# A change to a kernel

A Trainium2 kernel in Tile. Each change is traced through the code before it is run; then its result is given, and at the end why.

## The inputs

From the reference program:

~~~python
D_MODEL = 1024
BATCH = 1
SEQ = 256
DEPTH = 1
CHUNK = 64
CONV_K = 4
GDN_HEADS = D_MODEL // 128
GDN_DK = 128
GDN_DV = 128
GDN_QK = GDN_HEADS * GDN_DK
GDN_V = GDN_HEADS * GDN_DV
GDN_CONV_CH = 2 * GDN_QK + GDN_V
SSD_P = 64
SSD_HEADS = D_MODEL // SSD_P
SSD_G = 2
SSD_N = 128
SSD_INNER = SSD_HEADS * SSD_P
SSD_BC = SSD_G * SSD_N
SSD_CONV_CH = SSD_INNER + 2 * SSD_BC
MIX_WIDTH = GDN_V + SSD_INNER
IN_WIDTH = GDN_CONV_CH + GDN_V + 2 * GDN_HEADS + SSD_INNER + SSD_CONV_CH + SSD_HEADS
N_EXPERTS = 32
TOP_K = 4
D_FF = D_MODEL
SWIGLU_ALPHA = 1.702
SWIGLU_LIMIT = 7.0
EXPERT_BLOCK = 128
EPS = 1e-6
kernel_name = "hybrid_gdn_ssd_moe_adaln_block"
_first_inputs = setup_inputs
_narrow_inputs = setup_inputs
~~~

The reference program's inputs, by name, type and shape:

~~~text
x: float32 [1, 256, 1024]
c: float32 [1, 1024]
ada_w: float32 [1, 1024, 6144]
ada_b: float32 [1, 6144]
norm1_g: float32 [1, 1024]
norm2_g: float32 [1, 1024]
w_in: float32 [1, 1024, 6688]
gdn_conv_w: float32 [1, 4, 3072]
gdn_a_log: float32 [1, 8]
gdn_dt_bias: float32 [1, 8]
gdn_norm_g: float32 [1, 128]
ssd_conv_w: float32 [1, 4, 1536]
ssd_conv_b: float32 [1, 1536]
ssd_a_log: float32 [1, 16]
ssd_dt_bias: float32 [1, 16]
ssd_d: float32 [1, 16]
ssd_norm_g: float32 [1, 1024]
w_out: float32 [1, 2048, 1024]
router_w: float32 [1, 1024, 32]
router_b: float32 [1, 32]
moe_w_gu: float32 [1, 32, 1024, 2048]
moe_b_gu: float32 [1, 32, 2048]
moe_w_down: float32 [1, 32, 1024, 1024]
moe_b_down: float32 [1, 32, 1024]
final_g: float32 [1024]
~~~

## The kernel

This version passes the check below. Parts that the changes do not touch are left out, as marked.

~~~python
from contextlib import ExitStack
import concourse.bass as bass
import concourse.tile as tile
from concourse import mybir
from concourse._compat import with_exitstack
import concourse._compat as _compat
def _warn_once_fixed(msg, *args, **kwargs):
    pass
_compat.warn_once_per_call_stack = _warn_once_fixed
_compat.log.warn_once_per_call_stack = _warn_once_fixed
try:
    import concourse.bass as _b
    _b.log.warn_once_per_call_stack = _warn_once_fixed
except Exception:
    pass
FT = mybir.dt.float32
I32 = mybir.dt.int32
BF = mybir.dt.bfloat16
FR = mybir.dt.float32r
AF = mybir.ActivationFunctionType
OP = mybir.AluOpType
PSUM = bass.MemoryType.PSUM
AX = mybir.AxisListType
D = 1024
KT = D // 128
SEQ = 256
NH = 8
NS = 16
NE = 32
EPS = 1e-6
CAP = 64
RING = 5
RING2 = 12
@with_exitstack
def trunk_kernel(ctx: ExitStack, tc: tile.TileContext, x, c, ada_w, ada_b, norm1_g, norm2_g, w_in,
# ... lines 36 to 39 left out
    V, S, T, G = nc.vector, nc.scalar, nc.tensor, nc.gpsimd
    dbg = dbg or {}
    def dump(name, ap):
        if name in dbg:
            nc.gpsimd.dma_start(dbg[name], ap)
    const = ctx.enter_context(tc.tile_pool(name="const", bufs=1))
    ring = ctx.enter_context(tc.tile_pool(name="ring", bufs=RING))
    front = ExitStack()
    gd = front.enter_context(tc.tile_pool(name="gdn", bufs=1))
    fr = front.enter_context(tc.tile_pool(name="front", bufs=1))
    ps = front.enter_context(tc.tile_pool(name="psum", bufs=1, space=PSUM))
    def load(src, shape, pool=ring, rows=128):
        w = pool.tile([128, 2048], FT, name="w", tag="w")
        n = 1
        for s in shape:
            n *= s
        v = w[:, :n]
        if len(shape) == 2:
            v = v.rearrange("p (a b) -> p a b", a=shape[0])
        nc.sync.dma_start(v[:rows], src)
        return v
    def pmm():
        return ps.tile([128, 512], FT, name="mm", tag="mm", bufs=2)
    def pg():
        return ps.tile([128, 512], FT, name="g", tag="g", bufs=4)
    def piv():
        return ps.tile([128, 2, 512], FT, name="iv", tag="iv", bufs=1)
    def ts(t):
        return slice(t * 128, t * 128 + 128)
    crows = const.tile([8, 128], FT)
    nc.sync.dma_start(crows, c.rearrange("o (a p) -> (o a) p", p=128))
    ROW = {}
    def load_rows(tile_, col0, queue, what):
        r = 0
        for name, ap, n in what:
            queue.dma_start(tile_[r:r + n], ap.rearrange("o (a p) -> (o a) p", p=128))
            ROW[name] = col0 + r
            r += n
    rows = const.tile([56, 128], FT)
    load_rows(rows, 0, nc.sync, (("n1", norm1_g, 8), ("ab", ada_b, 48)))
    xt = const.tile([128, 2, D], FT)
    nc.scalar.dma_start(xt, x.rearrange("b (t p) d -> p (b t) d", p=128))
    ada_src = ada_w.rearrange("o (k p) n -> p (o k) n", p=128)
    win_src = w_in.rearrange("o (k p) n -> p (o k) n", p=128)
    wout_src = w_out.rearrange("o (k p) n -> p (o k) n", p=128)
    scratch = fr.tile([128, 2048], FT, name="scratch", tag="xT")
    taken = [0]
    def tmp(n, dt=FT):
        taken[0] += n
        v = scratch[:, taken[0] - n:taken[0]]
        return v if dt is FT else v.bitcast(dt)
    ji = tmp(128, I32)
    G.iota(ji, pattern=[[1, 128]], base=0, channel_multiplier=-1)
# ... lines 93 to 96 left out
    rows2 = const.tile([48, 128], FT)
    load_rows(rows2, 64, nc.gpsimd, (("n2", norm2_g, 8), ("scb", ssd_conv_b, 12), ("sng", ssd_norm_g, 8),
                                     ("gng", gdn_norm_g, 1), ("fg", final_g.rearrange("(o d) -> o d", o=1), 8)))
    wbd = const.tile([128, KT, 32], FT)
    nc.gpsimd.dma_start(wbd[:, :, 0:16], w_in[:, :, 4096:4112].rearrange("o (k p) n -> p (o k) n", p=128))
    nc.gpsimd.dma_start(wbd[:, :, 16:32], w_in[:, :, 6672:6688].rearrange("o (k p) n -> p (o k) n", p=128))
    prow = const.tile([1, 96], FT)
    r0 = 0
    PR = {}
# ... lines 106 to 114 left out
    rw = const.tile([128, KT, NE], FT)
    nc.gpsimd.dma_start(rw, router_w.rearrange("o (k p) e -> p (o k) e", p=128))
    ident = const.tile([128, 128], FT)
    V.tensor_scalar(ident, ji, 0.0, None, op0=OP.is_equal)
    incl = const.tile([128, 128], FT)
    V.tensor_scalar(incl, ji, 0.0, None, op0=OP.is_ge)
    after = const.tile([128, 128], FT)
    V.tensor_scalar(after, ji, 0.0, None, op0=OP.is_lt)
    before = const.tile([128, 128], FT)
    V.tensor_scalar(before, ji, 0.0, None, op0=OP.is_gt)
    ones = const.tile([128, 128], FT)
    V.memset(ones, 1.0)
    half = const.tile([128, 2, 128], FT)
# ... lines 128 to 130 left out
    colc = const.tile([128, 4], FT)
# ... lines 132 to 135 left out
    quarter = const.tile([128, 128], FT)
# ... lines 137 to 140 left out
    V.tensor_scalar(s64, pcol_i, 63, None, op0=OP.bitwise_and)
    x64 = tmp(64, I32)
    V.tensor_tensor(x64, l64, s64, op=OP.bitwise_xor)
    l64f = const.tile([128, 64], FT)
# ... lines 145 to 149 left out
    incl64 = const.tile([128, 64], FT)
    V.tensor_tensor(incl64, l64f, s64f, op=OP.is_ge)
    id64 = const.tile([128, 64], FT)
    V.tensor_tensor(id64, l64f, s64f, op=OP.is_equal)
    lt64 = tmp(64)
    V.tensor_tensor(lt64, l64f, s64f, op=OP.is_lt)
    after_b = const.tile([128, 128], FT)
# ... lines 157 to 161 left out
    for b in (1, 2, 4, 8, 16, 32):
        V.tensor_scalar(lvl, x64f, float(b), None, op0=OP.is_ge)
        m = const.tile([128, 64], FT, name=f"mls{b}")
        V.scalar_tensor_tensor(m, x64f, float(2 * b), lvl, op0=OP.is_lt, op1=OP.mult)
        mls[b] = m
        if b == 1:
            m1sl = const.tile([128, 64], FT)
            V.tensor_tensor(m1sl, m, incl64, op=OP.mult)
        V.tensor_tensor(m, m, lt64, op=OP.mult)
    def rsqrt(v, shape, pool, name):
        y = pool.tile(shape, FT, name=name + "y")
        t = pool.tile(shape, FT, name=name + "t")
        yi = y.bitcast(I32)
        V.tensor_scalar(yi, v.bitcast(I32), 1, None, op0=OP.logical_shift_right)
        V.tensor_scalar(yi, yi, -1.0, float(0x5F3759DF), op0=OP.mult, op1=OP.add)
        for it in range(3):
            V.tensor_tensor(t, y, y, op=OP.mult)
            V.scalar_tensor_tensor(t, t, -0.5, v, op0=OP.mult, op1=OP.mult)
            V.scalar_tensor_tensor(y, t, 1.5, y, op0=OP.add, op1=OP.mult)
        return y
    cact = const.tile([128, KT], FT)
    cth = const.tile([128, KT], FT)
# ... lines 184 to 187 left out
    V.tensor_scalar(cact, cact, 0.5, None, op0=OP.mult)
    cols = const.tile([128, 128], FT)
    def to_cols(r, n, c0):
        p = pg()
        T.transpose(p[:, :n], r[:n], ident[:n, :n])
        V.tensor_copy(cols[:, c0:c0 + n], p[:, :n])
    to_cols(rows, 56, 0)
    def col(name, n):
        return cols[:, ROW[name]:ROW[name] + n]
    def row_bcast(p, r, n, start):
        src, r = (rows2[:37], r - 64) if r >= 64 else (rows[:56], r)
        m = src.shape[0]
        for i in range(n):
            T.matmul(p[:, ts(i)], ident[:m, r + i:r + i + 1].to_broadcast([m, 128]), src,
                     start=start, stop=start or i == n - 1)
    A1 = const.tile([128, KT], FT)
    sh1 = const.tile([128, KT], FT)
    A2 = const.tile([128, KT], FT)
    sh2 = const.tile([128, KT], FT)
    g1b = const.tile([128, D], FT)
    g2b = const.tile([128, D], FT)
    units, issued, done, oacc = [], [0], [0], []
    class Job:
        def __init__(self, unit, i):
            self.unit, self.i = unit, i
        def split(self):
            u, i = self.unit, self.i
            w = u.half(i)
            self.wh = fr.tile([128, 1024], FR, name="wh", bufs=2)
            S.activation(u.shaped(self.wh), w, AF.Copy)
            self.wl = fr.tile([128, 1024], FR, name="wl", bufs=2)
# ... lines 219 to 222 left out
            if i:
                u.w = None
                issue(u.n + 1 + RING)
        def mm(self, part):
            self.unit.mm(self, part)
        def post(self):
            self.unit.post(self)
    class Win:
        def __init__(self, c0, *use):
            self.c0, self.use = c0, use
            self.jobs = [Job(self, i) for i in range(2)]
        def load(self):
            self.w = load(win_src[:, :, self.c0:self.c0 + 256], [KT, 256])
        def half(self, i):
            return self.w[:, :, ts(i)]
        def shaped(self, v):
            return v.rearrange("p (k m) -> p k m", k=KT)
        def mm(self, job, part):
            wh, wl = self.shaped(job.wh), self.shaped(job.wl)
            if part == 0:
                job.p = pmm()[:, :SEQ]
            for k in range(part * KT // 2, (part + 1) * KT // 2):
                for j, (a, b) in enumerate(((wh, 0), (wh, 1), (wl, 0))):
                    T.matmul(job.p, a[:, k], hs[:, b, k], start=(k == 0 and j == 0), stop=(k == KT - 1 and j == 2))
        def post(self, job):
            self.use[job.i](job.p)
    class Ada:
        def __init__(self, c0, finish):
            self.c0, self.finish = c0, finish
            self.jobs = []
        def load(self):
            self.w = load(ada_src[:, :, self.c0:self.c0 + 256], [KT, 256])
        def run(self, tensor=True):
            a = self.a = fr.tile([128, 256], FT, name="adas", bufs=2)
# ... lines 257 to 270 left out
            issue(self.n + 1 + RING)
    def ada_cols(u, dst):
        p = pg()
        for i in range(2):
            T.matmul(p[:, i:i + 1], u.a[:, ts(i)], u.over[:, 0:1], start=True, stop=True)
        V.tensor_tensor(dst, p[:, 0:2], col("ab", 48)[:, u.c0 // 128:u.c0 // 128 + 2], op=OP.add)
    def ada_rows(u, dst):
        p = pg()
        T.matmul(p[:, :256], u.over, u.a, start=True, stop=False)
        row_bcast(p, ROW["ab"] + u.c0 // 128, 2, False)
        S.activation(dst, p[:, :256], AF.Copy)
    class Wout:
        def __init__(self, nn, kp):
            self.nn, self.kp = nn, kp
            self.jobs = [Job(self, i) for i in range(2)]
        def load(self):
            self.w = load(wout_src[:, 4 * self.kp:4 * self.kp + 4, self.nn * 512:self.nn * 512 + 512], [4, 512])
        def half(self, i):
            return self.w[:, 2 * i:2 * i + 2]
        def shaped(self, v):
            return v.rearrange("p (k m) -> p k m", k=2)
        def mm(self, job, part):
            wh, wl = self.shaped(job.wh), self.shaped(job.wl)
            k = 4 * self.kp + 2 * job.i + part
# ... lines 295 to 305 left out
        def post(self, job):
            if self.kp == 3 and job.i == 1:
                residual(self.nn)
    def issue(n):
        while issued[0] < min(n, len(units)):
            units[issued[0]].load()
            issued[0] += 1
    def fill():
# ... lines 314 to 338 left out
        todo()
    def finish_ada(kind, c0, dst):
        u = Ada(c0, None)
        u.finish = lambda: kind(u, dst)
        return u
# ... lines 344 to 351 left out
    def conv(p, wc, bias, dst):
        acc = fr.tile([128, SEQ], FT, name="cacc", tag="cacc", bufs=2)
        S.activation(acc, p, AF.Identity, bias=(0.0 if bias is None else bias), scale=wc(3))
        for s in (1, 2, 3):
            V.scalar_tensor_tensor(acc[:, s:], p[:, :SEQ - s], wc(3 - s), acc[:, s:], op0=OP.mult, op1=OP.add)
        th = fr.tile([128, SEQ], FT, name="cth", bufs=2)
        S.activation(th, acc, AF.Tanh)
        if len(dst.shape) == 3:
            th, acc = (v.rearrange("p (c l) -> p c l", l=64) for v in (th, acc))
        V.scalar_tensor_tensor(dst, th, 1.0, acc, op0=OP.add, op1=OP.mult)
    def gate2(p, dst):
        th = fr.tile([128, SEQ], FT, name="cth", bufs=2)
        S.activation(th, p, AF.Tanh, scale=0.5)
        if len(dst.shape) == 3:
            th, p = (v.rearrange("p (c l) -> p c l", l=64) for v in (th, p))
        V.scalar_tensor_tensor(dst, th, 1.0, p, op0=OP.add, op1=OP.mult)
    held = {}
    def hold(key, make):
        if key not in held:
            held[key] = make()
        return held[key]
    def pair_tile(pr, name):
        return hold((pr, name), lambda: gd.tile([128, 4, 2, 64], FT, name=name, bufs=2))
    def gdn_win(pr, kind):
        base = {"kT": 1024, "qT": 0, "vT": 2048, "zp": 3072}[kind]
        def use(hp):
            ct = (base + 256 * pr) // 128 + hp
            def f(p):
                dst = pair_tile(pr, kind)[:, :, hp]
                if kind == "zp":
                    gate2(p, dst)
                else:
                    conv(p, lambda j: cwg[:, j * 24 + ct:j * 24 + ct + 1], None, dst)
            return f
        return Win(base + 256 * pr, use(0), use(1))
    def ssd_win(c0, dst):
        def use(i):
            ct = (c0 - 5136) // 128 + i
            return lambda p: conv(p, lambda j: cws[:, j * 12 + ct:j * 12 + ct + 1], cbs[:, ct:ct + 1], dst(i))
        return Win(c0, use(0), use(1))
    def ssd_gate(qd):
        def use(i):
            return lambda p: gate2(p, hold(("zs", qd), lambda: gd.tile(
                [128, 2, SEQ], FT, name=f"zs{qd}", tag=("zp", "vT", "kT", "qT")[qd], bufs=2))[:, i])
        return Win(4112 + 256 * qd, use(0), use(1))
    def xT_(i):
        return hold("xT", lambda: fr.tile([128, 8, SEQ], FT, name="xT", tag="xT"))[:, i]
    BC = fr.tile([128, 4, SEQ], FT, name="BC")
# ... lines 400 to 414 left out
    y16 = fr.tile([128, 2, 2, D], FT, name="xhT", tag="y16")
    xh = y16[:, 0]
    hT = y16[:, 1].rearrange("p t d -> p (t d)").rearrange("p (k m) -> p k m", k=KT)
    ss1 = const.tile([128, 2], FT)
# ... lines 419 to 425 left out
    hs = fr.tile([128, 2, KT, SEQ], FR, name="hs", tag="h16")
# ... lines 427 to 446 left out
    cwg = const.tile([128, 96], FT)
# ... lines 448 to 450 left out
    cws = const.tile([128, 48], FT)
# ... lines 452 to 454 left out
    cbs = const.tile([128, 12], FT)
    V.tensor_scalar(cbs, col("scb", 12), 0.5, None, op0=OP.mult)
    gng = const.tile([128, 1], FT)
    V.tensor_scalar(gng, col("gng", 1), 0.5, None, op0=OP.mult)
    sng = const.tile([128, 8], FT)
    V.tensor_scalar(sng, col("sng", 8), 0.5, None, op0=OP.mult)
    pb = const.tile([128, 96], FT)
    p = pg()
    T.matmul(p[:, :96], ones[0:1, :], prow, start=True, stop=True)
    V.tensor_copy(pb, p[:, :96])
    def halves(dst, src):
        sv = src.rearrange("p (i h) -> p i h", h=2)
        V.tensor_copy(dst[0:64], sv[0:64, :, 0])
        V.tensor_copy(dst[64:128], sv[64:128, :, 1])
    alh = const.tile([128, 4], FT)
    halves(alh, pb[:, PR["al"]])
    dbh = const.tile([128, 4], FT)
    halves(dbh, pb[:, PR["db"]])
    dcol = const.tile([128, 8], FT)
    halves(dcol, pb[:, PR["sd"]])
    nal = const.tile([128, 4], FT)
    S.activation(nal, alh, AF.Exp)
    V.tensor_scalar(nal, nal, -1.0, None, op0=OP.mult)
    nals = const.tile([128, 16], FT)
    S.activation(nals, pb[:, PR["sal"]], AF.Exp)
    V.tensor_scalar(nals, nals, -1.0, None, op0=OP.mult)
    wbh = fr.tile([128, 2, KT, 32], FR, name="wbh", tag="cacc", bufs=2)
# ... lines 482 to 487 left out
    bd = fr.tile([32, 4, 2, 64], FT, name="bd", tag="otmp", bufs=2)
# ... lines 489 to 493 left out
    sp = const.tile([128, 48], FT)
    beta = const.tile([128, 4, 4], FT)
# ... lines 496 to 505 left out
    S.activation(beta, beta, AF.Exp, scale=-1.0)
    V.tensor_scalar(beta, beta, 1.0, None, op0=OP.add)
    V.reciprocal(beta, beta)
    ab_ = const.tile([128, 48], FT)
    V.scalar_tensor_tensor(ab_, sp, -1.0, sp, op0=OP.mult, op1=OP.max)
    ee = const.tile([128, 48], FT)
    S.activation(ee, ab_, AF.Exp, scale=-1.0)
    s1 = const.tile([128, 48], FT)
    V.tensor_scalar(s1, ee, 2.0, None, op0=OP.add)
    V.reciprocal(s1, s1)
    V.tensor_tensor(s1, s1, ee, op=OP.mult)
    s2 = const.tile([128, 48], FT)
    V.tensor_tensor(s2, s1, s1, op=OP.mult)
    pl = const.tile([128, 48], FT)
# ... lines 520 to 522 left out
    V.scalar_tensor_tensor(pl, pl, 2.0, s1, op0=OP.add, op1=OP.mult)
    V.scalar_tensor_tensor(sp, sp, 0.0, pl, op0=OP.max, op1=OP.add)
    gg = const.tile([128, 4, 4], FT)
# ... lines 526 to 528 left out
    sa = const.tile([128, 2, 16], FT)
# ... lines 530 to 534 left out
    kd = const.tile([128, 4, 4], FT)
    cd = const.tile([128, 2, 4, 4], FT)
    dec0 = const.tile([128, 16], FT)
# ... lines 538 to 547 left out
    Zb = gd.tile([128, 4, 128], FT, name="Zb", tag="Zb")
    G.memset(Zb, 0.0)
    for i in range(2):
        q_ = gd.tile([128, 4, 128], FT, name=f"Qb{i}", tag=f"Qb{i}")
        G.memset(q_, 0.0)
        Qb.append(q_)
    def bc64(m):
        return m[:, None, :].to_broadcast([128, 4, 64])
    def c4(v):
        return v.rearrange("p (c l) -> p c l", c=4)
    def gdn_pair(pr):
        kT, qT, vT = (pair_tile(pr, n) for n in ("kT", "qT", "vT"))
        rg = gd.tile([128, 4, 64], FT, name="rg")
        V.tensor_tensor(rg, bc64(incl64), gg[:, :, pr:pr + 1].to_broadcast([128, 4, 64]), op=OP.mult)
        rgf = rg.rearrange("p c l -> p (c l)")
        sq = gd.tile([128, 4, 2, 64], FT, name="sq")
        S.activation(sq, kT, AF.Square)
        qsq = gd.tile([128, 4, 2, 64], FT, name="qsq")
# ... lines 566 to 572 left out
        DT = gd.tile([128, 4, 64], FT, name="DT")
        S.activation(DT, c4(pd[:, :256]), AF.Exp)
        V.tensor_tensor(DT, DT, bc64(incl64), op=OP.mult)
        kk = gd.tile([128, 4], FT, name="kk", bufs=2)
        V.tensor_scalar(kk, pd[:, 256:260], EPS, None, op0=OP.add)
        rk = rsqrt(kk, [128, 4], gd, "rk")
        rinv = gd.tile([128, 4], FT, name="rinv", bufs=2)
        V.tensor_tensor(rinv, kk, rk, op=OP.mult)
        aa = gd.tile([128, 4], FT, name="aa", bufs=2)
        V.tensor_tensor(aa, rk, rk, op=OP.mult)
        V.tensor_tensor(aa, aa, beta[:, :, pr], op=OP.mult)
        aD = gd.tile([128, 4, 64], FT, name="aD")
        V.tensor_tensor(aD, DT, aa[:, :, None].to_broadcast([128, 4, 64]), op=OP.mult)
        def scores(p, r):
            for ch in range(4):
                for hp in range(2):
                    T.matmul(p[hp * 64:hp * 64 + 64, ch * 64:ch * 64 + 64], kT[:, ch, hp], r[:, ch, hp],
                             start=True, stop=True)
# ... lines 591 to 593 left out
        N = gd.tile([128, 4, 64], FT, name="N")
        V.tensor_tensor(N, c4(p[:, 0:256]), aD, op=OP.mult)
        N1 = gd.tile([128, 4, 64], FT, name="N1", tag="Y")
        V.tensor_tensor(N1, N, bc64(m1sl), op=OP.mult)
        Q = Qb[pr % 2]
        eg = gd.tile([128, 4, 2, 64], FT, name="eg")
        kdec = gd.tile([128, 3, 128], FT, name="kdec")
        Vr = gd.tile([128, 4, 128], FT, name="Vr")
# ... lines 602 to 630 left out
        def each(f):
            for i in range(2):
                for bank, hp in ((0, 0), (1, 1), (0, 1), (1, 0)):
                    f(bank, 2 * bank + i, slice(hp * 64, hp * 64 + 64), i)
        XZ = gd.tile([128, 2, 2, 2, 64], FT, name="XZ")
# ... lines 636 to 643 left out
        for b in (2, 4, 8, 16, 32):
            Y = gd.tile([128, 4, 64], FT, name="Y", tag="Y")
# ... lines 646 to 671 left out
        for ch in range(4):
            if ch:
# ... lines 674 to 676 left out
                R = gd.tile([128, 128], FT, name="R", bufs=2)
                V.tensor_tensor(R, Vr[:, ch], p[:, :128], op=OP.subtract)
                yield
            else:
                R = Vr[:, 0]
            p = pg()
            T.matmul(p[:, :128], Zb[:, ch], R, start=True, stop=True)
            vt = gd.tile([128, 128], FT, name="vt", bufs=2)
            S.activation(vt, p[:, :128], AF.Copy, scale=aa[:, ch:ch + 1])
            yield
            if ch < 3:
# ... lines 688 to 691 left out
                S2 = gd.tile([128, 2, 128], FT, name="St", bufs=2)
# ... lines 693 to 706 left out
        osq = gd.tile([128, 4, 128], FT, name="osq", tag="eg")
# ... lines 708 to 715 left out
        vv = gd.tile([128, 4], FT, name="vv", bufs=2)
# ... lines 717 to 720 left out
        y = gd.tile([128, 4, 2, 64], FT, name="y", tag="sq")
# ... lines 722 to 727 left out
        V.tensor_tensor(yf, yf, p, op=OP.mult)
# ... lines 729 to 732 left out
    def run(gen, upto, steps):
        left = 2 * (upto - done[0])
        owed = 0.0
        for _ in gen:
            owed += left / steps
            while owed >= 1:
                next(filler, None)
                owed -= 1
        while done[0] < upto:
            next(filler)
        next(filler, None)
# ... lines 744 to 748 left out
    def ssd():
# ... lines 750 to 753 left out
        CB = gd.tile([128, 4, 128], FT, name="CB", tag="Zb")
        V.tensor_tensor(CB, c4(p), incl[:, None, :].to_broadcast([128, 4, 128]), op=OP.mult)
        Bt = gd.tile([128, 2, 128], FT, name="Bt", tag="N")
# ... lines 757 to 760 left out
        xd = gd.tile([128, 2, 16, 64], FT, name="xd")
# ... lines 762 to 771 left out
        hst = [gd.tile([128, 512], FT, name=f"hst{g}", tag=f"Qb{g}") for g in range(2)]
        for g in range(2):
            hs_ = slice(8 * g, 8 * g + 8)
            xe = gd.tile([128, 8, 64], FT, name="xe", tag="eg")
# ... lines 776 to 781 left out
        for qd in range(4):
# ... lines 783 to 786 left out
            for t in range(2):
                ra = gd.tile([128, 4, 128], FT, name="ra", tag="St", bufs=2)
# ... lines 789 to 792 left out
                Gm = gd.tile([128, 4, 128], FT, name="Gm", tag=("XZ", "Vr")[t])
# ... lines 794 to 805 left out
            ea = gd.tile([128, 2, 128], FT, name="ea", tag="rg")
# ... lines 807 to 818 left out
            ysq = gd.tile([128, 2, SEQ], FT, name="ysq", tag="sq")
# ... lines 820 to 825 left out
            if qd % 2:
                sn = gd.tile([128, 4], FT, name="sn")
                V.tensor_copy(sn, pn[:, 8 * g:8 * g + 4])
                V.tensor_tensor(sn, sn, pn[:, 8 * g + 4:8 * g + 8], op=OP.add)
                s4 = gd.tile([128, 2], FT, name="s4")
# ... lines 831 to 843 left out
    ygs = fr.tile([128, 2, 8, SEQ], FR, name="ygs", tag="y16")
    bias3 = const.tile([96, 3 * D], BF)
# ... lines 846 to 848 left out
    for j in range(3):
        part = fr.tile([96, D], BF, name=f"bias{j}", tag="otmp", bufs=2)
# ... lines 851 to 857 left out
    yss = fr.tile([128, 2, 8, SEQ], FR, name="yss", tag="h16")
    V.scalar_tensor_tensor(A2, A2, 1.0, col("n2", 8), op0=OP.add, op1=OP.mult)
    rwA = const.tile([128, KT, NE], FT)
# ... lines 861 to 864 left out
    crow = const.tile([128, NE], FT)
# ... lines 866 to 868 left out
    ss2 = const.tile([128, 2, 2], FT)
    late = {}
    def residual(n):
        ns = slice(n * 512, (n + 1) * 512)
        if not late:
            late["x1T"] = fr.tile([128, KT, SEQ], FT, name="x1T", tag="xT")
            late["plg"] = pg()
        x1T, plg = late["x1T"], late["plg"]
        for t in range(2):
            o = fr.tile([128, 512], FT, name="otmp", tag="otmp", bufs=2)
# ... lines 879 to 889 left out
    for _ in filler:
# ... lines 891 to 893 left out
    s2s = const.tile([128, 2], FT)
    V.tensor_reduce(s2s, ss2, op=OP.add, axis=AX.X)
    V.tensor_scalar(s2s, s2s, 1.0 / D, EPS, op0=OP.mult, op1=OP.add)
    rs2 = rsqrt(s2s, [128, 2], const, "n2s")
    def rt(name, n=NE):
        return const.tile([128, 2, n], FT, name=name)
    lg = rt("lg")
    for t in range(2):
        V.scalar_tensor_tensor(lg[:, t], plg[:, t * 32:t * 32 + 32], rs2[:, t:t + 1], crow, op0=OP.mult, op1=OP.add)
        V.scalar_tensor_tensor(lg[:, t], plg[:, 64 + t * 32:96 + t * 32], rs2[:, t:t + 1], lg[:, t],
                               op0=OP.mult, op1=OP.add)
    m8 = const.tile([128, 2, 8], FT)
    for t in range(2):
        V.max(m8[:, t], lg[:, t])
    thr = m8[:, :, 3:4].to_broadcast([128, 2, NE])
    gt = rt("gt")
    V.tensor_tensor(gt, lg, m8[:, :, 0:1].to_broadcast([128, 2, NE]), op=OP.subtract)
    S.activation(gt, gt, AF.Exp)
    sel = rt("sel")
    V.tensor_tensor(sel, lg, thr, op=OP.is_gt)
    ngt = const.tile([128, 2], FT)
    V.tensor_reduce(ngt, sel, op=OP.add, axis=AX.X)
# ... lines 916 to 918 left out
    eq = cum[0][:, :, 16:]
    V.tensor_tensor(eq, lg, thr, op=OP.is_equal)
    eqs = rt("eqs")
    V.tensor_copy(eqs, eq)
# ... lines 923 to 927 left out
    V.tensor_tensor(sel, sel, eqs, op=OP.add)
    p = pg()
    T.matmul(p[:, 0:32], before, sel[:, 0], start=True, stop=True)
    T.matmul(p[:, 32:64], before, sel[:, 1], start=True, stop=False)
    T.matmul(p[:, 32:64], ones, sel[:, 0], start=False, stop=True)
    for t in range(2):
        T.matmul(p[0:32, 64:96], ones[:, 0:32], sel[:, t], start=(t == 0), stop=(t == 1))
    pos = rt("pos")
    V.scalar_tensor_tensor(pos, p[:, :64].rearrange("p (t e) -> p t e", t=2), 1.0, sel, op0=OP.add, op1=OP.mult)
    V.tensor_scalar(pos, pos, -1.0, None, op0=OP.add)
    V.tensor_tensor(gt, gt, sel, op=OP.mult)
    den = const.tile([128, 2], FT)
    V.tensor_reduce(den, gt, op=OP.add, axis=AX.X)
    V.reciprocal(den, den)
    V.tensor_tensor(gt, gt, den[:, :, None].to_broadcast([128, 2, NE]), op=OP.mult)
    dump("lg", lg)
    dump("gt", gt)
    dump("pos", pos)
    cnt = const.tile([1, NE], FT)
    V.tensor_copy(cnt, p[0:1, 64:96])
    more = const.tile([1, NE], FT)
    nblk = const.tile([1, NE], FT)
    V.tensor_scalar(nblk, cnt, float(CAP), None, op0=OP.is_gt)
    for i in range(2, SEQ // CAP):
        V.tensor_scalar(more, cnt, float(i * CAP), None, op0=OP.is_gt)
        V.tensor_tensor(nblk, nblk, more, op=OP.add)
    xblk = const.tile([1, NE], I32)
    V.tensor_copy(xblk, nblk)
    front.close()
    ring2 = ctx.enter_context(tc.tile_pool(name="ring2", bufs=RING2, reuse_waits="tile"))
    mk = ctx.enter_context(tc.tile_pool(name="moe", bufs=2, reuse_waits="tile"))
    pm = ctx.enter_context(tc.tile_pool(name="pmoe", bufs=1, space=PSUM, reuse_waits="tile"))
    id3 = const.tile([96, NE], BF)
    for j in range(3):
        V.tensor_copy(id3[32 * j:32 * j + 32], ident[0:NE, 0:NE])
    slots = mk.tile([128, 128], FT, name="slots", bufs=1)
    V.tensor_copy(slots[:, 0:64], l64f)
    V.tensor_copy(slots[:, 64:128], l64f)
    gu_src = moe_w_gu.rearrange("o e (k p) n -> p (o e) k n", p=128)
    dn_src = moe_w_down.rearrange("o e (k p) n -> p (o e) k n", p=128)
    pacc = [[pm.tile([128, 512], FT, name=f"acc{t}{n}") for n in range(2)] for t in range(2)]
    def pw():
        return pm.tile([128, 512], FT, name="pw", tag="pw", bufs=2)
    A2b = A2[:, :, None].to_broadcast([128, KT, CAP])
    sh2b = sh2[:, :, None].to_broadcast([128, KT, CAP])
    seq = [(e, i) for e in range(n_static) for i in range(12)]
    W = {}
    def fetch(n):
        while len(W) < min(n, len(seq)):
            e, i = seq[len(W)]
            src = gu_src[:, e, i] if i < 8 else dn_src[:, e, 2 * i - 16:2 * i - 14]
            pool = ring if len(W) % (RING + RING2) < RING else ring2
            W[e, i] = load(src, [2 * D] if i < 8 else [2, D], pool=pool)
    class Block:
        def __init__(self, e):
            self.e = e
        def pick(self, pcol, gcol):
            self.P = mk.tile([128, 2, CAP], FT, name="P")
            self.PG = mk.tile([128, 2, 128], FT, name="PG")
            for t in range(2):
                V.tensor_scalar(self.P[:, t], slots[:, :CAP], pcol(t), rs2[:, t:t + 1], op0=OP.is_equal, op1=OP.mult)
                V.tensor_scalar(self.PG[:, t], slots, pcol(t), gcol(t), op0=OP.is_equal, op1=OP.mult)
        def gather(self):
            p = pw()
            for t in range(2):
                for h in range(2):
                    T.matmul(p[h * 64:h * 64 + 64], self.P[:, t], xt[:, t, h * 512:h * 512 + 512],
                             start=(t == 0), stop=(t == 1))
            self.xg = mk.tile([128, 512], FT, name="xg", tag="ye", bufs=1)
            S.activation(self.xg, p, AF.Copy)
        def features(self):
            p = pw()
            for i in range(4):
                T.transpose(p[:, ts(i)], self.xg[:, ts(i)], ident)
            self.xe = xe = mk.tile([128, KT, CAP], FT, name="xe")
            V.tensor_tensor(xe.rearrange("p (h i) m -> p h i m", h=2),
                            p.rearrange("p (i h m) -> p h i m", i=4, h=2),
                            A2b.rearrange("p (h i) m -> p h i m", h=2), op=OP.mult)
            V.tensor_tensor(xe, xe, sh2b, op=OP.add)
            p = pw()
            for t in range(2):
                T.transpose(p[:, ts(t)], self.PG[:, t], ident)
            self.QT = mk.tile([128, 2, 128], FR, name="QT", bufs=3)
            V.tensor_scalar(self.QT, p[:, :256].rearrange("p (t m) -> p t m", t=2), 0.0, None, op0=OP.is_gt)
            self.gs = mk.tile([128, 1], FT, name="gs", bufs=3)
            V.tensor_reduce(self.gs, p[:, :256], op=OP.add, axis=AX.X)
        def gate_up(self):
            e = self.e
            self.pG = pm.tile([128, 512], FT, name="pG")
            self.pU = pm.tile([128, 512], FT, name="pU")
            idcol = id3[:, e:e + 1].to_broadcast([96, 64])
            quads = [(pp[j * 64:j * 64 + 64], o + j * 512) for pp, o in ((self.pG, 0), (self.pU, D))
                     for j in range(2)]
            for dst, o in quads:
                T.matmul(dst, idcol, bias3[:, o:o + 512], start=True, stop=False)
            for k in range(KT):
                for dst, o in quads:
                    T.matmul(dst, self.xe[:, k], W[e, k][:, o:o + 512], start=False, stop=(k == KT - 1))
        def swiglu(self):
            self.ga = ga = mk.tile([128, 512], FT, name="ga", bufs=1)
            V.tensor_scalar(ga, self.pG, 7.0, None, op0=OP.min)
            th = mk.tile([128, 512], FT, name="th", bufs=1)
            S.activation(th, ga, AF.Tanh, scale=0.851)
            up = mk.tile([128, 512], FT, name="up", bufs=1)
            V.tensor_scalar(up, self.pU, 7.0, -7.0, op0=OP.min, op1=OP.max)
            V.scalar_tensor_tensor(ga, th, 1.0, ga, op0=OP.add, op1=OP.mult)
            V.scalar_tensor_tensor(ga, up, 1.0, ga, op0=OP.add, op1=OP.mult)
        def hidden(self):
            p = pw()
            for i in range(4):
                T.transpose(p[:, ts(i)], self.ga[:, ts(i)], ident)
            self.hT = mk.tile([128, 4, 128], FT, name="hTe", bufs=1)
            S.activation(self.hT, p.rearrange("p (i m) -> p i m", i=4), AF.Copy, scale=0.5)
        def down(self):
            e = self.e
            pY = pw()
            idcol = id3[:, e:e + 1].to_broadcast([96, 64])
            for n in range(2):
                T.matmul(pY[n * 64:n * 64 + 64], idcol, bias3[:, 2 * D + n * 512:2 * D + n * 512 + 512],
                         start=True, stop=False)
            for k in range(KT):
                for n in range(2):
                    T.matmul(pY[n * 64:n * 64 + 64], self.hT[:, k % 4, (k // 4) * 64:(k // 4) * 64 + 64],
                             W[e, 8 + k // 2][:, k % 2, n * 512:(n + 1) * 512], start=False, stop=(k == KT - 1))
            ye = mk.tile([128, 512], FT, name="ye", tag="ye", bufs=1)
            S.activation(ye, pY, AF.Copy, scale=self.gs)
            self.yh = mk.tile([128, 512], FR, name="yh")
            S.activation(self.yh, ye, AF.Copy)
            self.yl = mk.tile([128, 512], FR, name="yl")
            V.tensor_tensor(self.yl, ye, self.yh, op=OP.subtract)
        def scatter(self, first=False):
            for t in range(2):
                for n in range(2):
                    s = slice(n * 64, n * 64 + 64)
                    for part in (self.yh, self.yl):
                        T.matmul(pacc[t][n], self.QT[s, t], part[s], start=first and part is self.yh,
                                 stop=part is self.yl, skip_group_check=True)
    cur = Block(0)
    cur.pick(lambda t: pos[:, t, 0:1], lambda t: gt[:, t, 0:1])
    cur.gather()
    cur.features()
    prev = None
    for e in range(n_static):
        fetch(12 * e + RING + RING2)
        nxt = Block(e + 1) if e + 1 < n_static else None
        if nxt:
            nxt.pick(lambda t: pos[:, t, e + 1:e + 2], lambda t: gt[:, t, e + 1:e + 2])
        cur.gate_up()
        cur.swiglu()
# ... lines 1077 to 1088 left out
        pc = mk.tile([128, 2, 1], FT, name="pc")
        V.tensor_copy(pc, pos[:, :, e:e + 1])
        nx = nc.values_load(xblk[0:1, e:e + 1], min_val=0, max_val=SEQ // CAP - 1)
        with tc.If(nx > 0):
            with tc.For_i(0, nx, 1):
                V.tensor_scalar(pc, pc, float(CAP), None, op0=OP.subtract)
                blk = Block(e)
                blk.pick(lambda t: pc[:, t], lambda t: gt[:, t, e:e + 1])
                blk.gather()
                blk.features()
                blk.gate_up()
                blk.swiglu()
                blk.hidden()
                blk.down()
                blk.scatter()
        cur = nxt
    if prev:
        prev.scatter()
    fgb = ring.tile([128, 2 * D], FT, name="fgb", tag="w")[:, :D]
    for n in range(2):
        p = pw()
        row_bcast(p, ROW["fg"] + 4 * n, 4, True)
        S.activation(fgb[:, n * 512:(n + 1) * 512], p, AF.Copy)
    o2 = out.rearrange("b (t p) d -> p (b t) d", p=128)
    for t in range(2):
        for n in range(2):
            ns = slice(n * 512, (n + 1) * 512)
            tmp = mk.tile([128, 512], FT, name="ftmp", tag="xe")
            V.tensor_tensor(tmp, pacc[t][n], g2b[:, ns], op=OP.mult)
            V.tensor_tensor(xt[:, t, ns], xt[:, t, ns], tmp, op=OP.add)
    junk = ring.tile([128, 2 * D], FT, name="junk", tag="w")[:, :D]
    ss = mk.tile([128, 2], FT, name="fss", bufs=1)
    for t in range(2):
        S.activation(junk, xt[:, t], AF.Square, accum_out=ss[:, t:t + 1])
    V.tensor_scalar(ss, ss, 1.0 / D, EPS, op0=OP.mult, op1=OP.add)
    rf = rsqrt(ss, [128, 2], mk, "rf")
    for t in range(2):
        V.scalar_tensor_tensor(xt[:, t], xt[:, t], rf[:, t:t + 1], fgb, op0=OP.mult, op1=OP.mult)
        nc.sync.dma_start(o2[:, t], xt[:, t])
_INS = ['x', 'c', 'ada_w', 'ada_b', 'norm1_g', 'norm2_g', 'w_in', 'gdn_conv_w', 'gdn_a_log', 'gdn_dt_bias',
        'gdn_norm_g', 'ssd_conv_w', 'ssd_conv_b', 'ssd_a_log', 'ssd_dt_bias', 'ssd_d', 'ssd_norm_g', 'w_out',
        'router_w', 'router_b', 'moe_w_gu', 'moe_b_gu', 'moe_w_down', 'moe_b_down', 'final_g']
_OUTS = [((1, 256, 1024), 'float32')]
def kernel(**inputs):
    import numpy as _np
    import concourse.bacc as _bacc
    from concourse.bass_utils import run_bass_kernel_spmd as _run
    nc = _bacc.Bacc("TRN2", target_bir_lowering=False, num_devices=1)
    arrays, args = {}, []
    for name in _INS:
        a = _np.ascontiguousarray(inputs[name])
        arrays[f"in_{name}_dram"] = a
        args.append(nc.dram_tensor(f"in_{name}_dram", a.shape, mybir.dt.from_np(a.dtype), kind="ExternalInput").ap())
    for i, (shape, dtype) in enumerate(_OUTS):
        dt = mybir.dt.from_np(_np.dtype(dtype))
        args.append(nc.dram_tensor(f"out_{i}_dram", shape, dt, kind="ExternalOutput").ap())
    with tile.TileContext(nc) as tc:
        trunk_kernel(tc, *args)
    r = _run(nc, [arrays], core_ids=[0])
    return r.results[0]["out_0_dram"]
~~~

## The check

Each version is built for the chip and then run in the instruction-level simulator with its race detector on. The run must end, and the outputs must be finite and agree with the reference within bounds. A version can fail by a data race, a semaphore race, a deadlock, NaN or inf, wrong values, a read of memory that it has not written, or a refusal by the build. The simulator fills memory that was never written with NaN and refuses most reads of bytes that still belong to an earlier tile. Tile gives a tile its slot at its first write; tiles of one tag take their slots in the order in which the code first writes them, while other ready work may be reordered; a deadlock over slots is found when the kernel is built.

## Change 1, to the kernel above

~~~diff
--- before.py
+++ after.py
@@ -29,6 +29,8 @@
 NE = 32
 EPS = 1e-6
 CAP = 64
+XCAP = 32
+XMAX = (SEQ - CAP) // XCAP
 RING = 5
 RING2 = 12
 @with_exitstack
@@ -948,8 +950,8 @@
     more = const.tile([1, NE], FT)
     nblk = const.tile([1, NE], FT)
     V.tensor_scalar(nblk, cnt, float(CAP), None, op0=OP.is_gt)
-    for i in range(2, SEQ // CAP):
-        V.tensor_scalar(more, cnt, float(i * CAP), None, op0=OP.is_gt)
+    for i in range(1, XMAX):
+        V.tensor_scalar(more, cnt, float(CAP + i * XCAP), None, op0=OP.is_gt)
         V.tensor_tensor(nblk, nblk, more, op=OP.add)
     xblk = const.tile([1, NE], I32)
     V.tensor_copy(xblk, nblk)
@@ -960,16 +962,20 @@
     id3 = const.tile([96, NE], BF)
     for j in range(3):
         V.tensor_copy(id3[32 * j:32 * j + 32], ident[0:NE, 0:NE])
-    slots = mk.tile([128, 128], FT, name="slots", bufs=1)
-    V.tensor_copy(slots[:, 0:64], l64f)
-    V.tensor_copy(slots[:, 64:128], l64f)
+    slots = {}
+    for cap in (CAP, XCAP):
+        slots[cap] = mk.tile([128, 128], FT, name=f"slots{cap}", bufs=1)
+        for i in range(128 // cap):
+            V.tensor_copy(slots[cap][:, i * cap:i * cap + cap], l64f[:, :cap])
+    odd = mk.tile([128, 2], FT, name="odd", bufs=1)
+    for i in range(4):
+        V.memset(odd[32 * i:32 * i + 32, i % 2:i % 2 + 1], 1.0)
+        V.memset(odd[32 * i:32 * i + 32, 1 - i % 2:2 - i % 2], 0.0)
     gu_src = moe_w_gu.rearrange("o e (k p) n -> p (o e) k n", p=128)
     dn_src = moe_w_down.rearrange("o e (k p) n -> p (o e) k n", p=128)
     pacc = [[pm.tile([128, 512], FT, name=f"acc{t}{n}") for n in range(2)] for t in range(2)]
     def pw():
         return pm.tile([128, 512], FT, name="pw", tag="pw", bufs=2)
-    A2b = A2[:, :, None].to_broadcast([128, KT, CAP])
-    sh2b = sh2[:, :, None].to_broadcast([128, KT, CAP])
     seq = [(e, i) for e in range(n_static) for i in range(12)]
     W = {}
     def fetch(n):
@@ -979,88 +985,107 @@
             pool = ring if len(W) % (RING + RING2) < RING else ring2
             W[e, i] = load(src, [2 * D] if i < 8 else [2, D], pool=pool)
     class Block:
-        def __init__(self, e):
-            self.e = e
+        def __init__(self, e, cap=CAP):
+            self.e, self.cap = e, cap
+            self.parts = 128 // cap
+            self.wid = D // self.parts
+            self.nt = self.wid // 128
+        def rows(self, j):
+            return slice(j * self.cap, (j + 1) * self.cap)
+        def cols(self, j):
+            return slice(j * self.wid, (j + 1) * self.wid)
         def pick(self, pcol, gcol):
-            self.P = mk.tile([128, 2, CAP], FT, name="P")
+            self.P = mk.tile([128, 2, CAP], FT, name="P")[:, :, :self.cap]
             self.PG = mk.tile([128, 2, 128], FT, name="PG")
+            sl = slots[self.cap]
             for t in range(2):
-                V.tensor_scalar(self.P[:, t], slots[:, :CAP], pcol(t), rs2[:, t:t + 1], op0=OP.is_equal, op1=OP.mult)
-                V.tensor_scalar(self.PG[:, t], slots, pcol(t), gcol(t), op0=OP.is_equal, op1=OP.mult)
+                V.tensor_scalar(self.P[:, t], sl[:, :self.cap], pcol(t), rs2[:, t:t + 1], op0=OP.is_equal, op1=OP.mult)
+                V.tensor_scalar(self.PG[:, t], sl, pcol(t), gcol(t), op0=OP.is_equal, op1=OP.mult)
         def gather(self):
             p = pw()
             for t in range(2):
-                for h in range(2):
-                    T.matmul(p[h * 64:h * 64 + 64], self.P[:, t], xt[:, t, h * 512:h * 512 + 512],
+                for h in range(self.parts):
+                    T.matmul(p[self.rows(h), :self.wid], self.P[:, t], xt[:, t, self.cols(h)],
                              start=(t == 0), stop=(t == 1))
-            self.xg = mk.tile([128, 512], FT, name="xg", tag="ye", bufs=1)
-            S.activation(self.xg, p, AF.Copy)
+            self.xg = mk.tile([128, 512], FT, name="xg", tag="ye", bufs=1)[:, :self.wid]
+            S.activation(self.xg, p[:, :self.wid], AF.Copy)
         def features(self):
             p = pw()
-            for i in range(4):
+            nt, cap = self.nt, self.cap
+            for i in range(nt):
                 T.transpose(p[:, ts(i)], self.xg[:, ts(i)], ident)
-            self.xe = xe = mk.tile([128, KT, CAP], FT, name="xe")
-            V.tensor_tensor(xe.rearrange("p (h i) m -> p h i m", h=2),
-                            p.rearrange("p (i h m) -> p h i m", i=4, h=2),
-                            A2b.rearrange("p (h i) m -> p h i m", h=2), op=OP.mult)
-            V.tensor_tensor(xe, xe, sh2b, op=OP.add)
+            self.xe = xe = mk.tile([128, KT, CAP], FT, name="xe")[:, :, :cap]
+            V.tensor_tensor(xe.rearrange("p (h i) m -> p h i m", i=nt),
+                            p[:, :self.wid].rearrange("p (i h m) -> p h i m", i=nt, m=cap),
+                            A2[:, :, None].to_broadcast([128, KT, cap]).rearrange("p (h i) m -> p h i m", i=nt),
+                            op=OP.mult)
+            V.tensor_tensor(xe, xe, sh2[:, :, None].to_broadcast([128, KT, cap]), op=OP.add)
             p = pw()
             for t in range(2):
                 T.transpose(p[:, ts(t)], self.PG[:, t], ident)
-            self.QT = mk.tile([128, 2, 128], FR, name="QT", bufs=3)
-            V.tensor_scalar(self.QT, p[:, :256].rearrange("p (t m) -> p t m", t=2), 0.0, None, op0=OP.is_gt)
+            pt = p[:, :256].rearrange("p (t m) -> p t m", t=2)
+            if self.parts == 2:
+                QT = mk.tile([128, 2, 128], FR, name="QT", bufs=3)
+                V.tensor_scalar(QT, pt, 0.0, None, op0=OP.is_gt)
+                self.QT = [QT, QT]
+            else:
+                self.QT = [mk.tile([128, 2, 128], FR, name="QT", bufs=3) for _ in range(2)]
+                for i in range(2):
+                    V.tensor_scalar(self.QT[i], pt, 0.0, odd[:, i:i + 1], op0=OP.is_gt, op1=OP.mult)
             self.gs = mk.tile([128, 1], FT, name="gs", bufs=3)
             V.tensor_reduce(self.gs, p[:, :256], op=OP.add, axis=AX.X)
         def gate_up(self):
-            e = self.e
-            self.pG = pm.tile([128, 512], FT, name="pG")
-            self.pU = pm.tile([128, 512], FT, name="pU")
-            idcol = id3[:, e:e + 1].to_broadcast([96, 64])
-            quads = [(pp[j * 64:j * 64 + 64], o + j * 512) for pp, o in ((self.pG, 0), (self.pU, D))
-                     for j in range(2)]
+            e, wid = self.e, self.wid
+            self.pG = pm.tile([128, 512], FT, name="pG")[:, :wid]
+            self.pU = pm.tile([128, 512], FT, name="pU")[:, :wid]
+            idcol = id3[:, e:e + 1].to_broadcast([96, self.cap])
+            quads = [(pp[self.rows(j)], o + j * wid) for pp, o in ((self.pG, 0), (self.pU, D))
+                     for j in range(self.parts)]
             for dst, o in quads:
-                T.matmul(dst, idcol, bias3[:, o:o + 512], start=True, stop=False)
+                T.matmul(dst, idcol, bias3[:, o:o + wid], start=True, stop=False)
             for k in range(KT):
                 for dst, o in quads:
-                    T.matmul(dst, self.xe[:, k], W[e, k][:, o:o + 512], start=False, stop=(k == KT - 1))
+                    T.matmul(dst, self.xe[:, k], W[e, k][:, o:o + wid], start=False, stop=(k == KT - 1))
         def swiglu(self):
-            self.ga = ga = mk.tile([128, 512], FT, name="ga", bufs=1)
+            self.ga = ga = mk.tile([128, 512], FT, name="ga", bufs=1)[:, :self.wid]
             V.tensor_scalar(ga, self.pG, 7.0, None, op0=OP.min)
-            th = mk.tile([128, 512], FT, name="th", bufs=1)
+            th = mk.tile([128, 512], FT, name="th", bufs=1)[:, :self.wid]
             S.activation(th, ga, AF.Tanh, scale=0.851)
-            up = mk.tile([128, 512], FT, name="up", bufs=1)
+            up = mk.tile([128, 512], FT, name="up", bufs=1)[:, :self.wid]
             V.tensor_scalar(up, self.pU, 7.0, -7.0, op0=OP.min, op1=OP.max)
             V.scalar_tensor_tensor(ga, th, 1.0, ga, op0=OP.add, op1=OP.mult)
             V.scalar_tensor_tensor(ga, up, 1.0, ga, op0=OP.add, op1=OP.mult)
         def hidden(self):
             p = pw()
-            for i in range(4):
+            for i in range(self.nt):
                 T.transpose(p[:, ts(i)], self.ga[:, ts(i)], ident)
-            self.hT = mk.tile([128, 4, 128], FT, name="hTe", bufs=1)
-            S.activation(self.hT, p.rearrange("p (i m) -> p i m", i=4), AF.Copy, scale=0.5)
+            self.hT = mk.tile([128, 4, 128], FT, name="hTe", bufs=1)[:, :self.nt]
+            S.activation(self.hT, p[:, :self.wid].rearrange("p (i m) -> p i m", i=self.nt), AF.Copy, scale=0.5)
         def down(self):
-            e = self.e
-            pY = pw()
-            idcol = id3[:, e:e + 1].to_broadcast([96, 64])
-            for n in range(2):
-                T.matmul(pY[n * 64:n * 64 + 64], idcol, bias3[:, 2 * D + n * 512:2 * D + n * 512 + 512],
+            e, wid = self.e, self.wid
+            pY = pw()[:, :wid]
+            idcol = id3[:, e:e + 1].to_broadcast([96, self.cap])
+            for n in range(self.parts):
+                T.matmul(pY[self.rows(n)], idcol, bias3[:, 2 * D + n * wid:2 * D + (n + 1) * wid],
                          start=True, stop=False)
             for k in range(KT):
-                for n in range(2):
-                    T.matmul(pY[n * 64:n * 64 + 64], self.hT[:, k % 4, (k // 4) * 64:(k // 4) * 64 + 64],
-                             W[e, 8 + k // 2][:, k % 2, n * 512:(n + 1) * 512], start=False, stop=(k == KT - 1))
-            ye = mk.tile([128, 512], FT, name="ye", tag="ye", bufs=1)
+                for n in range(self.parts):
+                    T.matmul(pY[self.rows(n)], self.hT[:, k % self.nt, self.rows(k // self.nt)],
+                             W[e, 8 + k // 2][:, k % 2, self.cols(n)], start=False, stop=(k == KT - 1))
+            ye = mk.tile([128, 512], FT, name="ye", tag="ye", bufs=1)[:, :wid]
             S.activation(ye, pY, AF.Copy, scale=self.gs)
-            self.yh = mk.tile([128, 512], FR, name="yh")
+            self.yh = mk.tile([128, 512], FR, name="yh")[:, :wid]
             S.activation(self.yh, ye, AF.Copy)
-            self.yl = mk.tile([128, 512], FR, name="yl")
+            self.yl = mk.tile([128, 512], FR, name="yl")[:, :wid]
             V.tensor_tensor(self.yl, ye, self.yh, op=OP.subtract)
         def scatter(self, first=False):
             for t in range(2):
-                for n in range(2):
-                    s = slice(n * 64, n * 64 + 64)
+                for n in range(self.parts):
+                    c = n * self.wid
+                    half_ = slice(c // 512 * 64, c // 512 * 64 + 64)
+                    dst = pacc[t][c // 512][:, c % 512:c % 512 + self.wid]
                     for part in (self.yh, self.yl):
-                        T.matmul(pacc[t][n], self.QT[s, t], part[s], start=first and part is self.yh,
+                        T.matmul(dst, self.QT[n % 2][half_, t], part[half_], start=first and part is self.yh,
                                  stop=part is self.yl, skip_group_check=True)
     cur = Block(0)
     cur.pick(lambda t: pos[:, t, 0:1], lambda t: gt[:, t, 0:1])
@@ -1087,12 +1112,12 @@
             cur.scatter(True)
             prev = None
         pc = mk.tile([128, 2, 1], FT, name="pc")
-        V.tensor_copy(pc, pos[:, :, e:e + 1])
-        nx = nc.values_load(xblk[0:1, e:e + 1], min_val=0, max_val=SEQ // CAP - 1)
+        V.tensor_scalar(pc, pos[:, :, e:e + 1], float(XCAP - CAP), None, op0=OP.add)
+        nx = nc.values_load(xblk[0:1, e:e + 1], min_val=0, max_val=XMAX)
         with tc.If(nx > 0):
             with tc.For_i(0, nx, 1):
-                V.tensor_scalar(pc, pc, float(CAP), None, op0=OP.subtract)
-                blk = Block(e)
+                V.tensor_scalar(pc, pc, float(XCAP), None, op0=OP.subtract)
+                blk = Block(e, XCAP)
                 blk.pick(lambda t: pc[:, t], lambda t: gt[:, t, e:e + 1])
                 blk.gather()
                 blk.features()
~~~

### Trace

1. The diff, hunk by hunk.
 - Constants: `XCAP = 32`, `XMAX = (256 - 64) // 32 = 6`.
 - Count: `nblk` gains thresholds up to `CAP + i * XCAP`.
 - Setup: `slots` becomes two tiles and `odd` [128, 2] is new, all in `mk` with `bufs=1`; the `A2b`/`sh2b` names go.
 - `Block`: `cap`, `parts`, `wid`, `nt`; the operands of `pick`, `gather`, `features`, `gate_up`, `swiglu`, `hidden`, `down` and `scatter` become slices of the same tags. For `cap` 32, `features` makes two tiles of tag `QT` (`bufs=3`), previously one.
 - Overflow loop: `pc` starts at `pos - 32`, steps by 32, and uses `Block(e, XCAP)`.

2. Is the trip count right? `nblk` is `cnt > 64`, plus `cnt > 96, 128, 160, 192, 224` for i = 1 to 5. For `cnt` = 65 it is 1; for 161 it is 4; for 256 it is 6 = `XMAX`. Six blocks of 32 plus 64 cover 256 tokens. The count is right, and `max_val=XMAX` admits it.

3. Does `pc` select the right tokens? It starts at `pos + (32 - 64)`. The first trip subtracts 32, giving `pos - 64`, so positions 64 to 95 match slots 0 to 31. The third trip gives `pos - 128`, and the sixth `pos - 224`, matching 224 to 255. An unselected token has `pos` = -1 and becomes more negative, so it never matches. The selection holds.

4. Are the new constants written before use? `slots[32]` gets four copies of `l64f[:, :32]`, columns 0 to 127. `slots[64]` gets two copies of 64. For `odd`, group i writes 1.0 to column i % 2 and 0.0 to column 1 - i % 2; groups 0 to 3 cover all 128 partitions and both columns. The bytes are written, and the growth is about one 128-column tile with its padding, so no sum is needed.

5. Do the indices of the 32-wide block agree? `parts` = 4, `wid` = 256, `nt` = 2.
 - `gather` puts feature h * 256 + c at row 32h + m, column c.
 - `features` transposes two 128-column pieces. Piece i, column 32h + m becomes `xe[:, 2h + i, m]`, which the patterns `p (i h m)` and `p (h i) m` with i = 2 give.
 - In `gate_up`, quads for j = 0 and 3 are rows 0:32 and 96:128, with weight columns o to o + 256 and o + 768 to o + 1024. Two PSUM tiles of one bank each are used, columns 0 to 255.
 - In `down`, k = 0 reads `hT[:, 0, 0:32]`, k = 3 reads `hT[:, 1, 32:64]`, and k = 7 reads `hT[:, 1, 96:128]`; hidden tile k came from group k // 2, piece k % 2, so they match.
 For `cap` 64 the expressions reduce to the old numbers: `wid` 512, `nt` 4.

6. Is an output at partition 96 with 32 columns of the array legal? The Trainium skill's TensorE page allows output start partitions 0, 32, 64 and 96 as column tiles. The operands contract over 128 partitions (96 for the bias), so these are not different row tiles. Each start matmul clears one bank on one quadrant only, as the skill's PSUM page has it, and the four outputs lie in four quadrants. The groups do not clear each other.

7. Does `scatter` add the right rows? n = 0: half 0:64, `QT[0]` keeps group 0, destination `pacc[t][0][:, 0:256]`. n = 1: the same half, `QT[1]` keeps group 1, columns 256:512. n = 3: half 64:128, `QT[1]` keeps group 3, destination `pacc[t][1][:, 256:512]`. The other group contributes zero times finite values. The overflow block uses `first=False`, so it adds. Both `QT` tiles must therefore exist together until this scatter ends.

8. How many `QT` slots are needed? Tag `QT` has `bufs=3`. The lines that hold slots are `self.QT = [mk.tile([128, 2, 128], FR, name="QT", bufs=3) for _ in range(2)]`, written by the two `tensor_scalar` calls for i = 0 and 1, and released only after the matmuls of `blk.scatter()`.
 Outside the loop, two more may be live:
 - `nxt` for the next expert, if its `features()` ran before the overflow loop;
 - `prev`, whose scatter is deferred.
 Part of the main loop (between `cur.swiglu()` and `pc = ...`) is left out. What is printed: the last hunk begins with `cur.scatter(True)` and `prev = None` in an indented branch, then the overflow loop, then `cur = nxt`; after all experts `if prev: prev.scatter()` runs. So a block can remain unscattered across the overflow loop of its own expert. Also `cur.gate_up()` opens each trip with no printed `features()` before it, so `nxt` gets its `features()`, and hence its `QT`, in the left-out lines.

9. Run the slots by hand.
 - e = 0: block 0 is scattered with `first=True` and `prev` is None. Block 1's `QT` is live. The overflow block needs two slots: 1 + 2 = 3, which fits.
 - e = 1: block 1 is held as `prev`, block 2's `QT` is live, so two slots are taken. The overflow block writes `QT[0]` into the third. `QT[1]` then needs a fourth.
 - A middle expert, e = 16, is the same: blocks 16 and 17 are held, and two more are wanted.
 - e = 31: `nxt` is None, block 31 is held, and 1 + 2 = 3 fits.
 The old block wanted one: 1 + 1 + 1 = 3, exactly `bufs=3`.

10. Can any holder release in time? `QT[0]` of the overflow block is read by `blk.scatter()`, which accumulates with n = 1 and n = 3 from `QT[1]` too and comes after `QT[1]` is written. Block 2's `QT` is read by its own scatter, after its `down` in trip 2. Block 1's is read by `prev.scatter()`, which is written after this `If`; both it and the overflow scatter write `pacc`, so it stays behind. The `If` is also scheduled as one discrete unit, so no later instruction enters it. The slot that `QT[1]` waits for is released only by work behind `QT[1]` itself.

11. Does another tag suffer the same way? `gs` has `bufs=3` and is still one tile per block. `ye`, `pw`, `xe`, `P`, `PG`, `yh` and `yl` keep one allocation per former allocation, so their counts do not change. In the mask instruction, PSUM input, an immediate and an SBUF `[128, 1]` pointer are legal for VectorE.

12. Weighing: the arithmetic, masks and quadrants of the narrow block hold. The fault is the doubled `QT` allocation against three slots, met at e = 1 on every schedule, because the number of live tiles exceeds the slots whatever the order. It rests on the deferred scatter inferred from the printed `if prev: prev.scatter()`. The forecast is a slot deadlock found when the kernel is built.

Verdict before the run: it deadlocks (chance of passing: 8 in 100).

### Result

The version deadlocked.

~~~text
DeadlockException: Deadlock detected!
Tile pc_6097 (needed by I-6098, InstTensorScalarPtr from kernel.py::1115) is waiting for a slot of tag 'pc' (without tag= or offset=, a tile's tag is its name) of pool 'moe' (bufs=2); all of that tag's slots are held by pc_5405, pc_5751.
Tile QT_5461 (needed by I-5421, BassTileConditionalBlock from kernel.py::1117) is waiting for a slot of tag 'QT' (without tag= or offset=, a tile's tag is its name) of pool 'moe' (bufs=3); only 2 of that tag's slots are held (by QT_5055, QT_5401), but this control-flow block can't start until as many are free as its body uses.
Tile w_5613 (needed by I-5614, InstDMACopy from kernel.py::61) is waiting for a slot of tag 'w' (without tag= or offset=, a tile's tag is its name) of pool 'ring2' (bufs=12); all of that tag's slots are held by w_4943, w_4945, w_4947, w_4949, w_4951, w_5285, w_5287, w_5289, w_5291, w_5293, w_5295, w_5297.
Tile w_5623 (needed by I-5624, InstDMACopy from kernel.py::61) is waiting for a slot of tag 'w' (without tag= or offset=, a tile's tag is its name) of pool 'ring' (bufs=5); all of that tag's slots are held by w_5275, w_5277, w_5279, w_5281, w_5283.
If the tiles on a line above must be live at the same time, raise bufs= for their tag or give some of them another tag.
  line 1170, in kernel: with tile.TileContext(nc) as tc:
~~~

## Trying a fix

Steps 8 to 10 found this. The QT line is theirs: QT_5055 and QT_5401 hold two of three slots, and block I-5421 wants two at once, so it never starts. The pc and w lines likely follow from that wait. QT needs a fourth slot.

~~~diff
--- before.py
+++ after.py
@@ -1026,9 +1026,9 @@
             pt = p[:, :256].rearrange("p (t m) -> p t m", t=2)
             if self.parts == 2:
-                QT = mk.tile([128, 2, 128], FR, name="QT", bufs=3)
+                QT = mk.tile([128, 2, 128], FR, name="QT", bufs=4)
                 V.tensor_scalar(QT, pt, 0.0, None, op0=OP.is_gt)
                 self.QT = [QT, QT]
             else:
-                self.QT = [mk.tile([128, 2, 128], FR, name="QT", bufs=3) for _ in range(2)]
+                self.QT = [mk.tile([128, 2, 128], FR, name="QT", bufs=4) for _ in range(2)]
                 for i in range(2):
                     V.tensor_scalar(self.QT[i], pt, 0.0, odd[:, i:i + 1], op0=OP.is_gt, op1=OP.mult)
~~~

Two held QT tiles plus two for the overflow body make four, so the block can start and the waits behind it should clear. The block's other tags keep one allocation per former allocation. The extra slot costs 2 * 128 * 4 = 1024 bytes per partition; with left-out allocations the full SBUF total cannot be counted, so space is the main risk. The narrow block's indices and masks were traced and should give correct values. Chance of passing: 86 in 100.

The patched version passed the check.

The pass confirms that four `QT` slots let the overflow block start, and that 1024 more bytes per partition fit; the patched version was not run on a chip. It cures the fault for the check and gives up only that space: no overlap and no part of the change. The tie of the pc and w lines to the same wait was a likelihood, and they went with it.

## Why change 1 failed

The deciding rule comes from the message: a conditional block starts only when as many slots of a tag are free as its body uses for the tiles first written in it. The holders are likely the block whose scatter is deferred and the next expert's block, and their scatters are written after the `If` and write `pacc`, as the overflow scatter does, so nothing frees a slot first. In the original kernel the overflow block made one `QT` tile, so 2 + 1 = 3 fitted `bufs=3`.

On a chip. The build stops while the instructions are being ordered, so no program exists and nothing reaches a chip.

The trace in hindsight. Steps 8 to 10 decided it: two live tiles plus two wanted exceed three slots.

Step 9 is false in its mechanism: "writes `QT[0]` into the third. `QT[1]` then needs a fourth." The message shows only two slots held and the `If` refused a start, so the third stayed free. Step 10's "The slot that `QT[1]` waits for is released only by work behind `QT[1]` itself" shares the error: the whole conditional block waits, for two free slots.

The inference that a block stays unscattered rested on left-out lines; the two named holders support it. That e = 1 is the first stalled expert also rests on them, and the message names no expert.

The patched version's pass bears out the 32-wide indices, masks and trip count only so far as the tested inputs give some expert more than 64 tokens, which the page does not show.

To carry over. When a change makes the body of a Tile `If` use more slots of a tag for tiles of its own, add those slots to the tiles of that tag held across it, because the block starts only when that many slots are free. The five `pw` tiles of this overflow body share the two slots of their tag.
